# A change to a kernel

A Trainium2 kernel in Tile. Each change is traced through the code before it is run; then its result is given, and at the end why.

## The inputs

From the reference program:

~~~python
D_MODEL = 1024
BATCH = 1
SEQ = 512
DEPTH = 1
ROPE_THETA = 500000.0
POS_OFFSET_MAX = 4096
MLA_HEADS = 8
MLA_NOPE = 64
MLA_ROPE = 32
MLA_V = 64
Q_LORA = 256
KV_LORA = 128
ATTN_QBLOCK = 128
MOBA_HEADS = 8
MOBA_HD = 64
MOBA_ROT = MOBA_HD // 4
MOBA_BLOCK = 256
MOBA_TOPK = 3
MOBA_QCHUNK = 128
MIX_WIDTH = MLA_HEADS * MLA_V + MOBA_HEADS * MOBA_HD
IN_COLS = Q_LORA + KV_LORA + MLA_ROPE + 3 * MOBA_HEADS * MOBA_HD
N_EXPERTS = 32
MOE_TOPK = 4
D_FF = 1024
SWIGLU_LIMIT = 7.0
SWIGLU_ALPHA = 1.702
MOE_BLOCK = 128
DN_ALPHA = (2.0 * DEPTH) ** 0.25
DN_BETA = (8.0 * DEPTH) ** -0.25
kernel_name = 'hymba_mla_moba_gptoss_deepnorm'
~~~

The reference program's inputs, by name, type and shape:

~~~text
x: float32 [1, 512, 1024]
positions: int32 [1, 512]
w_in: float32 [1, 1024, 1952]
q_a_norm: float32 [1, 256]
w_q_b: float32 [1, 256, 768]
kv_a_norm: float32 [1, 128]
w_kv_b: float32 [1, 128, 1024]
w_o: float32 [1, 1024, 1024]
ln1_g: float32 [1, 1024]
ln1_b: float32 [1, 1024]
w_router: float32 [1, 1024, 32]
b_router: float32 [1, 32]
w_gate: float32 [1, 32, 1024, 1024]
b_gate: float32 [1, 32, 1024]
w_up: float32 [1, 32, 1024, 1024]
b_up: float32 [1, 32, 1024]
w_down: float32 [1, 32, 1024, 1024]
b_down: float32 [1, 32, 1024]
ln2_g: float32 [1, 1024]
ln2_b: float32 [1, 1024]
~~~

## The kernel

This version passes the check below. Parts that the changes do not touch are left out, as marked.

~~~python
import math
from contextlib import ExitStack
import numpy as np
import concourse.bass as bass
import concourse.tile as tile
from concourse import mybir
from concourse._compat import with_exitstack
F32 = mybir.dt.float32
F32R = mybir.dt.float32r
BF16 = mybir.dt.bfloat16
I32 = mybir.dt.int32
AF = mybir.ActivationFunctionType
ALU = mybir.AluOpType
AX = mybir.AxisListType
PSUM = bass.MemoryType.PSUM
DRAM = bass.MemoryType.DRAM
P = 128
T = 512
NT = T // P
D = 1024
KD = D // P
E = 32
FF = 1024
DN_ALPHA = 2.0 ** 0.25
# ... lines 25 to 27 left out
NBMAX = 64
# ... lines 29 to 38 left out
        off = sum(c.shape[1] for c in cols)
# ... lines 40 to 43 left out
    put("iota", np.tile(np.arange(T)[None, :], (P, 1)))
# ... lines 45 to 77 left out
def kernel_body(ctx: ExitStack, tc: tile.TileContext, a: dict, out: bass.AP, dbg=None):
    nc = tc.nc
    dbg = dbg or {}
    V, S, G, PE = nc.vector, nc.scalar, nc.gpsimd, nc.tensor
    cp = ctx.enter_context(tc.tile_pool(name="cp", bufs=1))
    ring = ctx.enter_context(tc.tile_pool(name="ring", bufs=8))
    dr = ctx.enter_context(tc.tile_pool(name="dr", bufs=1, space=DRAM))
    def rtile(name, dt=F32):
        return ring.tile([P, 4096], dt, tag="ring", name=name)
    NW = CONST.shape[1]
    x1d = dr.tile([T, D], F32, name="x1d")
# ... lines 89 to 92 left out
    xh, xl, xT, wQ, wK, wV, attnT, qmT, kmT = (k8(t_) for t_ in (hxh, hxl, hq, hat, hwk, hwv, hat, hq, hk))
# ... lines 94 to 97 left out
    wo = [t_.rearrange("p (k c) -> p k c", k=4) for t_ in (hwk, hwv)]
# ... lines 99 to 101 left out
    def C(name):
        o, n = _C[name]
        return cst[:, o:o + n]
# ... lines 105 to 107 left out
    identb, cmaskb, ustrb, onesb = (cstb[:, i, :] for i in range(4))
    epst = cp.tile([P, 3], F32, name="epst")
    dumm = epst[:, 2:3]
    tokc = cp.tile([P, NT - 1, 3], BF16, name="tokc")
# ... lines 112 to 126 left out
    ident = C("ident")
# ... lines 128 to 130 left out
    def bank(name):
        return pp.tile([P, 512], F32, tag="b", name=name)
    pE = tc.alloc_tile_pool(name="pE", bufs=1, side="right")
    qkT = pE.tile([P, 8, T], F32, name="qkT")
    vmo = pE.tile([P, NT, 512], F32, name="vmo")
    pB = tc.alloc_tile_pool(name="pB", bufs=1)
# ... lines 137 to 142 left out
    def proj_k(ps, k, h, l, n, ts_=range(NT)):
# ... lines 144 to 154 left out
        for dst, sh, off in ((sn, 0.0, 0.0), (cn, 0.25, math.pi / 2)):
# ... lines 156 to 170 left out
    sins = []
# ... lines 172 to 182 left out
    pjA = [bank(f"pjA{t}") for t in range(NT)]
    tq = trig()
# ... lines 185 to 192 left out
    class Proj:
# ... lines 194 to 198 left out
        def adv(self, n=1):
            for _ in range(n):
                next(self.steps, None)
        def split(self, g):
            if g >= 3 * KD or g in self.spl:
                return
            if g == 2 * KD:
                assert prep_done[0]
                nc.sync.dma_start(wV, a["wB"][2])
            w = (wQ, wK, wV)[g // KD]
            self.spl[g] = wsplit(w[:, g % KD, :], 512, f"s{g}")
# ... lines 210 to 232 left out
        def evac(self, ci, t, ps):
# ... lines 234 to 249 left out
            def tr():
                pt = bank(f"ptok{ci}_{t}")
# ... lines 252 to 255 left out
            self.pend.append(tr)
    pj = Proj()
    lat = pB.tile([P, NT, 416], F32, name="lat")
    latT = pB.tile([P, 3, T], F32, name="latT")
    junk = pB.tile([P, 256], BF16, name="junk")
    ss = pB.tile([P, 2, NT], F32, name="ss")
    kro = pB.tile([P, NT, 4, 32], F32, name="kro")
    krt = pB.tile([P, 4, NT, 16], F32, name="krt")
    SC_A = 1.0 / math.sqrt(96.0)
    pj.split(0)
    pj.split(1)
    for _ in tq:
        pass
    for dst in sins:
        S.activation(dst, dst, AF.Sin)
    for t in range(NT):
        S.activation(junk[:, 0:256], pjA[t][:, 0:256], AF.Square, accum_out=ss[:, 0, t:t + 1])
        S.activation(junk[:, 0:128], pjA[t][:, 256:384], AF.Square, accum_out=ss[:, 1, t:t + 1])
    S.activation(ss[:, 0, :], ss[:, 0, :], AF.Sqrt, scale=1.0 / 256, bias=epst[:, 0:1])
    S.activation(ss[:, 1, :], ss[:, 1, :], AF.Sqrt, scale=1.0 / 128, bias=epst[:, 0:1])
    for t in range(NT):
        S.copy(lat[:, t, 384:416], pjA[t][:, 384:416])
    pj.adv(2)
    V.reciprocal(ss, ss)
    V.tensor_scalar(ss[:, 0, :], ss[:, 0, :], SC_A, None, ALU.mult)
    kx1, kx2 = lat[:, :, 384:400], lat[:, :, 400:416]
    cA, sA = cs[:, 0, :, 0:16], cs[:, 1, :, 0:16]
    for t in range(NT):
        V.tensor_scalar(lat[:, t, 0:256], pjA[t][:, 0:256], ss[:, 0, t:t + 1], None, ALU.mult)
        V.tensor_scalar(lat[:, t, 256:384], pjA[t][:, 256:384], ss[:, 1, t:t + 1], None, ALU.mult)
    pj.adv(3)
    G.tensor_tensor(krt[:, 0], kx1, cA, ALU.mult)
    G.tensor_tensor(krt[:, 1], kx2, sA, ALU.mult)
    G.tensor_tensor(krt[:, 2], kx2, cA, ALU.mult)
    G.tensor_tensor(krt[:, 3], kx1, sA, ALU.mult)
    G.tensor_tensor(kro[:, :, 0, 0:16], krt[:, 0], krt[:, 1], ALU.subtract)
    G.tensor_tensor(kro[:, :, 0, 16:32], krt[:, 2], krt[:, 3], ALU.add)
    G.tensor_copy(kro[:, :, 1:4, :], kro[:, :, 0:1, :].to_broadcast([P, NT, 3, 32]))
    for t in range(NT):
        pt = bank(f"plat{t}")
# ... lines 296 to 300 left out
    pt = bank("pkr")
# ... lines 302 to 307 left out
    for h in range(8):
        if h % 2 == 0:
            ps = bank(f"pkn{h}")
# ... lines 311 to 313 left out
        ps = bank(f"pqm{h}")
# ... lines 315 to 326 left out
        ps = bank(f"pvm{t}")
# ... lines 328 to 332 left out
    class Unit:
# ... lines 334 to 340 left out
        def scores(self):
            pr, i, n, pool, tg = self.pr, self.i, self.n, self.pool, self.tg
            mla = pr < 4
            qs = slice(i * P, (i + 1) * P)
            self.sc = sc = [bank(f"sc{tg}_{s}") for s in range(2)]
            for s in range(2):
                lo = 64 * s
                if mla:
                    PE.matmul(sc[s][:, :n], qmT[0:96, 2 * pr + s, qs], kmT[0:96, 2 * pr + s, :n],
                              start=True, stop=False)
                else:
                    PE.matmul(sc[s][:, :n], qkT[lo:lo + 64, pr - 4, qs], qkT[lo:lo + 64, pr, :n],
                              start=True, stop=False)
            for s in range(2):
                PE.matmul(sc[s][:, i * P:n], identb, cmaskb, start=False, stop=True)
            nmrs = pool.tile([P, 4], F32, tag="nm", name="nm" + tg, bufs=3)
            self.nm, self.rs = nmrs[:, 0:2], nmrs[:, 2:4]
            self.pb = pb0 if self.un % 2 else pool.tile([P, 2, T], F32, tag="pb", name="pb" + tg)
            for s in range(2):
                V.tensor_reduce(self.nm[:, s:s + 1], sc[s][:, :n], AX.X, ALU.max, negate=True)
            for s in range(2):
                S.activation(self.pb[:, s, :n], sc[s][:, :n], AF.Exp, bias=self.nm[:, s:s + 1], scale=1.0,
                             accum_out=self.rs[:, s:s + 1])
        def norm(self):
            n = self.n
            V.reciprocal(self.rs, self.rs)
            for s in range(2):
                V.tensor_scalar(self.pb[:, s, :n], self.pb[:, s, :n], self.rs[:, s:s + 1], None, ALU.mult)
        def trans(self):
            n, i = self.n, self.i
            self.PT = PTb[self.un % 2]
            for s in range(2):
                pt = bank(f"pt{self.tg}_{s}")
                for j in range(i + 1):
                    PE.transpose(pt[:, j * P:(j + 1) * P], self.pb[:, s, j * P:(j + 1) * P], ident)
                if s == 0:
                    V.tensor_copy(self.PT[:, s, 0:n], pt[:, 0:n])
                else:
                    S.copy(self.PT[:, s, 0:n], pt[:, 0:n])
        def av(self):
            pr, i = self.pr, self.i
            pv = bank("av" + self.tg)
            v, hh = (vml, pr) if pr < 4 else (vmo, pr - 4)
            for j in range(i + 1):
                for s in range(2):
                    c0 = (2 * hh + s) * 64
# ... lines 387 to 450 stand in the diff
    pB.release()
    accp = ctx.enter_context(tc.tile_pool(name="accp", bufs=1))
    acc = accp.tile([P, NT, D], F32, name="acc")
    RT = accp.tile([P, NT, 5, E], BF16, name="RT")
    PG = accp.tile([P, NT, 2 * E], F32, name="PG")
    TTr = accp.tile([P, T], F32R, name="TT")
    TT = TTr.bitcast(F32)
    psel = accp.tile([96, E], BF16, name="psel")
    ordi = accp.tile([1, E], I32, name="ordi")
    nbi = accp.tile([1, 1], I32, name="nbi")
    cnt = accp.tile([P, E + 1], F32, name="cnt")
    rank = accp.tile([P, 1], F32, name="rank")
    capc = accp.tile([P, 1], F32, name="capc")
    nbc = accp.tile([P, 1], F32, name="nbc")
# ... lines 465 to 470 stand in the diff
    lng = p2.tile([P, 2, D], F32, name="lng")
    wr = p2.tile([P, KD, E], F32, name="wr")
    bst = [acc[0:96, 2 + i, :] for i in range(2)]
# ... lines 474 to 479 stand in the diff
    nc.sync.dma_start(lng[:, 0, :], a["ln1_g"].partition_broadcast(P))
    nc.sync.dma_start(lng[:, 1, :], a["ln1_b"].partition_broadcast(P))
    nc.sync.dma_start(wr, a["w_router"])
    nc.sync.dma_start(br, a["b_router"].partition_broadcast(P))
    lnb = p2.tile([P, KD], F32, name="lnb")
    nc.sync.dma_start(lnb, a["ln1_bT"])
    load_acc(1)
    def wload(src, e, name, nchunk=1):
        sv = src[e].rearrange("o (p k) f -> p (o k f)", p=P)
        ts = []
        for h in range(2):
            w = rtile(f"{name}{h}")
            n = 4096 // nchunk
            for c in range(nchunk):
                nc.sync.dma_start(w[:, n * c:n * c + n], sv[:, 4096 * h + n * c:4096 * h + n * c + n])
            ts.append(w.rearrange("p (k f) -> p k f", k=4))
        return ts
    e0 = bass.ds(0, 1)
    early = [wload(a["w_gate"], e0, "wg0"), wload(a["w_up"], e0, "wu0")]
# ... lines 499 to 502 left out
    def bias_prep(i):
# ... lines 504 to 506 left out
        G.tensor_tensor(bs[64:96], bs[64:96], b3[64:96, i], ALU.subtract)
        yield
        S.copy(b3[32:64, i], bs[32:64])
        S.copy(b3[64:96, i], bs[64:96])
        G.tensor_tensor(bs[64:96], bs[64:96], b3[64:96, i], ALU.subtract)
        yield
# ... lines 513 to 523 stand in the diff
        for k in range(KD):
            PE.matmul(pb_[:, 0:E], lnb[:, k:k + 1].to_broadcast([P, P]), wr[:, k, :], start=(k == 0),
                      stop=(k == KD - 1))
        V.tensor_tensor(br, br, pb_[:, 0:E], ALU.add)
# ... lines 528 to 538 stand in the diff
        S.activation(nb, mv[:, 1:2], AF.Sqrt, scale=1.0, bias=epst[:, 1:2])
        yield
        for h in range(2):
            hs = slice(512 * h, 512 * h + 512)
# ... lines 543 to 554 stand in the diff
            V.scalar_tensor_tensor(x1[:, hs], z[:, hs], nb, lng[:, 1, hs], ALU.mult, ALU.add)
        nc.sync.dma_start(x1d[t * P:(t + 1) * P, :], x1)
        if "x1" in dbg:
            nc.sync.dma_start(dbg["x1"][t * P:(t + 1) * P, :], x1)
        yield
# ... lines 560 to 567 stand in the diff
        pl2 = bank(f"pl2{t}")
        PE.matmul(pl2[:, 0:E], ls, sel32, start=True, stop=True)
        lg = p2.tile([P, E], F32, tag="lg", name=f"lg{t}")
        V.scalar_tensor_tensor(lg, pl2[:, 0:E], nb, br, ALU.mult, ALU.add)
        if "lg" in dbg:
            nc.sync.dma_start(dbg["lg"][:, t, :], lg)
        mx = p2.tile([P, 8], F32, tag="mx8", name=f"mx8{t}")
        mi = p2.tile([P, 8], mybir.dt.uint32, tag="mi8", name=f"mi8{t}")
        tv = p2.tile([P, 4], F32, tag="tv", name=f"tv{t}")
        ts, nv0 = tsn[:, t, 0:1], tsn[:, t, 1:2]
        mif = p2.tile([P, 4], F32, tag="mif", name=f"mif{t}")
        eq = p2.tile([P, 4, E], F32, tag="eq", name=f"eq{t}")
        V.max(mx, lg)
        if t == NT - 1:
# ... lines 582 to 592 stand in the diff
        V.tensor_tensor(eq, iota[:, 0:E].unsqueeze(1).to_broadcast([P, 4, E]),
                        mif.unsqueeze(2).to_broadcast([P, 4, E]), ALU.is_equal)
        V.tensor_reduce(maskd[:, t, 0, :], eq.rearrange("p k e -> p e k"), AX.X, ALU.max)
        V.tensor_scalar(nv0, mx[:, 0:1], -1.0, None, ALU.mult)
        S.activation(tv, mx[:, 0:4], AF.Exp, bias=nv0, scale=1.0, accum_out=ts)
        S.activation(pg[:, t, 1, :], lg, AF.Exp, bias=nv0, scale=1.0)
        yield
        ppx = bank(f"ppx{t}")
        PE.matmul(ppx[:, 0:E], ustrb, maskd[:, t, 0, :], start=True, stop=(t == 0))
        for t2 in range(t):
# ... lines 603 to 701 stand in the diff
    ip = p3.tile([P, 2], F32, name="ip")
    iz = p3.tile([P, 4], F32, name="iz")
    Yo = [z_.rearrange("p a b -> p (a b)").rearrange("p (a b) -> p a b", a=2) for z_ in Z]
    ipo = iz[:, 0:2]
    def bdown_load():
        b = p3.tile([P, D], F32, tag="xg", name="bds")[0:96]
# ... lines 708 to 710 left out
    def bdown_prep(b):
        S.copy(bd3, b)
        V.tensor_tensor(bd3[32:64], b[32:64], bd3[32:64].bitcast(F32), ALU.subtract)
# ... lines 714 to 730 left out
    def gather(n, ii, ix, large):
# ... lines 732 to 735 left out
        xg = p3.tile([P, D], F32, tag="xg", name=f"xg{n}")
        G.indirect_dma_start(out=xg[0:Cn], out_offset=None, in_=x1d,
                             in_offset=bass.IndirectOffsetOnAxis(ap=ii[0:Cn], axis=0))
        return xg
    def route_info(n, oh, rhs_t, large):
# ... lines 741 to 746 left out
        V.tensor_reduce(gt[:, 0:nx], xs[:, 0:nx, 2:5], AX.X, ALU.add)
        return ii, ix, gt
    def route(n, oh, rhs_t, large):
        ii, ix, gt = route_info(n, oh, rhs_t, large)
# ... lines 751 to 757 stand in the diff
            for j in range(4):
# ... lines 759 to 783 stand in the diff
                q = (c - lam) % 4
                PE.matmul(ps[32 * c:32 * c + 32, 0:256], ht[:, k, :], wd[k // 4][:, k % 4, q * 256:(q + 1) * 256],
                          start=(k == 0), stop=(k == KD - 1))
    def swi_g1(n, pgt, N):
        g = p3.tile([P, N], F32, tag=f"g{N}", name=f"g{n}")
        sg = p3.tile([P, 512], F32, tag="sg", name=f"sg{n}")[:, 0:N]
        V.tensor_scalar(g, pgt, 7.0, None, ALU.min)
        S.activation(sg, g, AF.Sigmoid, scale=1.702)
        return g, sg
    def swi_g2(g, sg):
        V.tensor_tensor(g, g, sg, ALU.mult)
    def swi_u(n, g, pup, N):
        u = p3.tile([P, 512], F32, tag="sg", name=f"u{n}") if N == 512 else \
            p3.tile([P, N], F32, tag=f"u{N}", name=f"u{n}")
# ... lines 798 to 800 left out
    class Combine:
        def __init__(self, pair, grp, t, first):
            self.pair, self.grp, self.t, self.first = pair, grp, t, first
        def prep(self):
            ts_ = slice(self.t * P, (self.t + 1) * P)
# ... lines 806 to 833 left out
        ts_ = slice(t * P, (t + 1) * P)
# ... lines 835 to 854 left out
        pt = ps_tr(f"pht{n}")
# ... lines 856 to 859 left out
    nop2 = lambda: None
    def step_small(n, par, xt, sel, wg, wu, wd, ix, gt, cbs, pre=nop2, mid=nop2):
# ... lines 862 to 866 left out
        g, sg = swi_g1(n, pg_, 512)
# ... lines 868 to 877 left out
        pu_ = ps_gu(f"pu{n}")
# ... lines 879 to 886 left out
            cbs[3].mm()
            cbs[3].add()
# ... lines 889 to 901 stand in the diff
        swi_g2(g, sg)
        mid()
        gz, sgz = swi_g1(f"z{n}", pgz[:, 0:256], 256)
        pu_ = ps_gu(f"pu{n}")
        puz = ps_gu(f"puz{n}")
# ... lines 907 to 912 stand in the diff
        hT = transpose_h(n, h)
        mat32(puz[:, 0:256], xt, wu, sel, b3[:, 1, :], range(KD - 1, KD))
        mid2()
        h32 = swi_u(f"z{n}", gz, puz[:, 0:256], 256)
        pd = ps_gu(f"pd{n}")
        mat64(pd, hT, wd, None, None, par, range(0, 4))
        hT3 = p3.tile([P, KD, 32], F32, tag="hT3", name=f"hT3{n}")
        pt = ps_tr(f"pht3{n}")
# ... lines 921 to 952 left out
        t2 = ob[:, 1152:1152 + NBMAX]
# ... lines 954 to 957 left out
        on = ob[0:32, 1700:1700 + P]
# ... lines 959 to 973 left out
        ps = ps_tr("ovs").rearrange("p a b -> p (a b)")
# ... lines 975 to 977 left out
        V.tensor_scalar(t2, ind, C("eid"), None, ALU.mult)
# ... lines 979 to 1029 left out
        wg = wload(a["w_gate"], es, f"wg{s}")
        us, ds = ([rtile(f"{n}{s}{h}") for h in range(2)] for n in ("wu", "wd"))
# ... lines 1032 to 1052 left out
    lam_of, nl = {}, 0
    for s in range(E):
        if LARGE[s]:
# ... lines 1056 to 1062 stand in the diff
        scr_off[0] += n
        return scr[0:rows, o:o + n]
    pbk = sct(2 * E)
    pcol = sct(E, E)
    def prep_counts():
        pc = bank("pc")
        for t in range(NT):
            PE.matmul(pc[:, 0:E], onesb, maskd[:, t, 0, :], start=(t == 0), stop=(t == NT - 1))
        for t in range(NT):
            PE.matmul(pc[:, E:E + 1], maskd[:, t].rearrange("p a e -> p (a e)"), onesb[:, 0:1],
                      start=(t == 0), stop=(t == NT - 1))
        ptt = bank("ptt")
        for t in range(NT):
            PE.transpose(ptt[:, t * P:(t + 1) * P], pg[:, t].rearrange("p a e -> p (a e)"), ident)
        V.tensor_copy(cnt, pc[:, 0:E + 1])
        krow = sct(E)
        kcol = sct(1)
        V.scalar_tensor_tensor(krow, cnt[:, 0:E], 32.0, C("keyrow"), ALU.mult, ALU.add)
        V.scalar_tensor_tensor(kcol, cnt[:, E:E + 1], 32.0, C("keycol"), ALU.mult, ALU.add)
        S.copy(TTr, ptt)
        gtj = sct(E)
        V.tensor_scalar(gtj, krow, kcol, None, ALU.is_gt)
        V.tensor_reduce(rank, gtj, AX.X, ALU.add)
        V.tensor_scalar(psel, C("seqrow")[0:96], rank[0:96], None, ALU.is_equal)
# ... lines 1087 to 1093 stand in the diff
        V.tensor_copy(ordi, po[0:1, 0:E])
        ppg = bank("ppg").rearrange("p (t c) -> p t c", t=NT)[:, :, 0:2 * E]
        for t in range(NT):
            PE.matmul(ppg[:, t, :], TT[:, t * P:(t + 1) * P], pbk, start=True, stop=True)
        V.tensor_copy(PG, ppg)
        gs = PG[:, :, E:2 * E]
        gr = p3.tile([P, NT, E], F32, tag="g256", name="gr")
        V.tensor_copy(RT[:, :, 2, :], gs)
        V.tensor_tensor(gr, gs, RT[:, :, 2, :], ALU.subtract)
        V.tensor_copy(RT[:, :, 3, :], gr)
        V.tensor_tensor(gr, gr, RT[:, :, 3, :], ALU.subtract)
        V.tensor_copy(RT[:, :, 4, :], gr)
    pl_ = PG[:, :, E - 1]
    nonm, memb, nbb = sct(NT), sct(NT // 2).bitcast(BF16), sct(1, E).bitcast(BF16)[:, 0:1]
    def late_prep():
        V.tensor_scalar(capc, rank, float(NLARGE), 32.0, ALU.is_lt, ALU.mult)
# ... lines 1110 to 1115 stand in the diff
        V.tensor_copy(nbb, nbc[0:E])
        V.tensor_scalar(memb, pl_, 0.0, None, ALU.is_ge)
        V.tensor_scalar(nonm, pl_, 0.0, None, ALU.is_lt)
    def late_pe():
        pn = bank("pn")
        PE.matmul(pn[0:1, 0:1], nbb, onesb[0:E, 0:1], start=True, stop=True)
        V.tensor_copy(nbi, pn[0:1, 0:1])
        pe = bank("plr")
        for t in range(NT):
            PE.matmul(pe[:, t:t + 1], ustrb, memb[:, t:t + 1], start=True, stop=(t == 0))
            for t2 in range(t):
                PE.matmul(pe[:, t:t + 1], onesb, memb[:, t2:t2 + 1], start=False, stop=(t2 == t - 1))
        for t in range(NT):
            PE.matmul(pe[:, 8:9], onesb, memb[:, t:t + 1], start=(t == 0), stop=(t == NT - 1))
        ex, off = sct(NT + 1), sct(NT)
        tk_ = C("tokid")
        V.tensor_copy(ex[:, 0:NT], pe[:, 0:NT])
        V.tensor_copy(ex[:, NT:NT + 1], pe[:, 8:9])
        V.tensor_tensor(off, tk_[:, 0:NT], tk_[:, NT:2 * NT], ALU.add)
        V.tensor_scalar(off, off, ex[:, NT:NT + 1], None, ALU.add)
        V.scalar_tensor_tensor(off, ex[:, 0:NT], -2.0, off, ALU.mult, ALU.add)
        V.tensor_tensor(off, off, nonm, ALU.mult)
        V.tensor_tensor(pl_, ex[:, 0:NT], off, ALU.add)
    outv = out.rearrange("t (h d) -> (t h) d", h=2)
    lnv = {}
    def ln2_stats(t):
        st = p3.tile([P, 2, 6], F32, tag="lnst", name=f"lnst2{t}", bufs=2)
        mv = p3.tile([P, 2], F32, tag="lnmv", name=f"lnmv2{t}", bufs=4)
        nb = p3.tile([P, 2], F32, tag="lnnb", name=f"lnnb2{t}", bufs=4)
# ... lines 1145 to 1149 left out
    def ln2_apply(t, mode, later=None):
        mv, nb = lnv[t]
# ... lines 1152 to 1154 left out
        for h in range(2):
            hs = slice(512 * h, 512 * h + 512)
# ... lines 1157 to 1185 left out
        g, sg = swi_g1(n, pg_, 512)
# ... lines 1187 to 1218 left out
        pu_ = ps_gu(f"pu{n}")
# ... lines 1220 to 1243 left out
        S.activation(sd, dl, AF.Sqrt, scale=1.0, bias=epst[:, 1:2])
# ... lines 1245 to 1248 left out
        G.indirect_dma_start(out=outv, out_offset=bass.IndirectOffsetOnAxis(ap=idx, axis=0), in_=res, in_offset=None)
# ... lines 1250 to 1252 left out
    def redo(nv):
# ... lines 1254 to 1257 left out
        for t in range(NT):
# ... lines 1259 to 1262 left out
            for c in range(2):
                av = acc[:, t, c * 512:(c + 1) * 512]
                V.scalar_tensor_tensor(av, av, oh[:, T + t:T + t + 1], cb[c], ALU.mult, ALU.add)
        overflow(nv)
        S.activation(dumm, epst[:, 0:1], AF.Sqrt)
        for t in range(NT):
            ln2_stats(t)
            ln2_apply(t, "AA")
# ... lines 1271 to 1277 stand in the diff
    ohs = {}
    for s in range(E):
        if s == 0:
            weights[1] = (next1[0], wload(a["w_up"], e1, "wu1"), wload(a["w_down"], e1, "wd1"))
        elif s + 2 < E:
# ... lines 1283 to 1286 left out
        wg, wu, wd = weights.pop(s)
        xg, ix, gt = routed.pop(s, (None, None, None))
        def ld(s=s):
# ... lines 1290 to 1293 left out
        def oh_(s=s):
            if s + 2 < E:
                ohs[s + 2] = roh(s + 2)
                if s + 2 == E - 1:
                    G.tensor_copy(ohf, ohs[s + 2][:, :, 0:64])
        lam = lam_of.get(s)
        args = (xts.pop(s), psel[:, s:s + 1], wg, wu, wd, ix, gt)
        if s == 0:
            def mid0():
# ... lines 1303 to 1312 stand in the diff
            if s == E - 2:
                ixp = ix
            step_small(s, s % 2, *args, queue, oh_, ld)
# ... lines 1316 to 1378 left out
~~~

## The check

Each version is built for the chip and then run in the instruction-level simulator with its race detector on. The run must end, and the outputs must be finite and agree with the reference within bounds. A version can fail by a data race, a semaphore race, a deadlock, NaN or inf, wrong values, a read of memory that it has not written, or a refusal by the build. The simulator fills memory that was never written with NaN and refuses most reads of bytes that still belong to an earlier tile. Tile gives a tile its slot at its first write; tiles of one tag take their slots in the order in which the code first writes them, while other ready work may be reordered; a deadlock over slots is found when the kernel is built.

## Change 1, to the kernel above

~~~diff
--- before.py
+++ after.py
@@ -387,64 +387,39 @@
                     PE.matmul(pv[64 * s:64 * s + 64, 0:P], v[:, j, c0:c0 + 64],
                               self.PT[:, s, j * P:(j + 1) * P], start=(j == 0), stop=(j == i))
             S.copy(attnT[:, pr, i * P:(i + 1) * P], pv[:, 0:P])
-            if pr >= 4:
-                moba_av[i] += 1
     pipe = [None, None]
-    def run_units(units, fill, flush=False):
-        for u in units + ([None, None] if flush else []):
+    def run_units(units, fill):
+        for u in units:
             p1, p2_ = pipe
-            if u is not None:
-                u.scores()
+            u.scores()
             if p1 is not None:
                 p1.trans()
             fill(u, 0)
             if p2_ is not None:
                 p2_.av()
-            if u is not None:
-                u.norm()
+            u.norm()
             fill(u, 1)
             pipe[:] = [u, p1]
     seqB = [(pr, i) for i in range(NT) for pr in range(4)] + [(pr, 0) for pr in range(4, 8)]
-    mix_pos = [0]
     mixps = {}
-    moba_av = [0] * NT
-    mix_seq = [(0, k) for k in range(KD)] + [(1, k) for k in range(4)] + [(NT - 1, k) for k in range(4)]
-    mix_seq += [(1, k) for k in range(4, KD)] + [(2, k) for k in range(KD)] + [(NT - 1, 4)]
-    def mix_step():
-        if mix_pos[0] == len(mix_seq):
-            return False
-        t, k = mix_seq[mix_pos[0]]
-        if k >= 4 and moba_av[t] < 4:
-            return False
-        mix_pos[0] += 1
-        last = t == NT - 1
-        if k == 0 or (last and k == 4):
-            mixps[t] = [bank(f"mx{t}{k}{h}") for h in range(2)]
+    def mix(t, k):
+        if k == 0:
+            mixps[t] = [bank(f"mx{t}{h}") for h in range(2)]
         ps = mixps[t]
-        ts_ = slice(t * P, (t + 1) * P)
         for h in range(2):
             hs = slice(512 * h, 512 * h + 512)
-            for kk in range(4, KD) if last and k >= 4 else (k,):
-                PE.matmul(ps[h], attnT[:, kk, ts_], wo[kk // 4][:, kk % 4, hs],
-                          start=(kk == 0 or (last and kk == 4)), stop=(kk == KD - 1 or (last and kk == 3)))
-            if last and k >= 4:
-                z = acc[:, t, hs]
-                V.tensor_tensor(z, z, ps[h], ALU.add)
-                ln3(h)
-            elif k == KD - 1 or (last and k == 3):
+            PE.matmul(ps[h], attnT[:, k, t * P:(t + 1) * P], wo[k // 4][:, k % 4, hs], start=(k == 0),
+                      stop=(k == KD - 1))
+            if k == KD - 1:
                 z = acc[:, t, hs]
                 V.scalar_tensor_tensor(z, z, DN_ALPHA, ps[h], ALU.mult, ALU.add)
-        return True
-    def mix_to(n):
-        while mix_pos[0] < n and mix_step():
-            pass
     def bfill(u, w):
         if u.pr >= 4 or u.i == 3:
             pj.adv(100)
             while pj.pend:
                 pj.pend.pop(0)()
-            if u.pr >= 4 and w:
-                mix_to(min(3, u.pr - 3))
+            if u.pr >= 4 and w and u.pr < 7:
+                mix(0, u.pr - 4)
         else:
             pj.adv(1)
     run_units([Unit(pr, i, pB) for pr, i in seqB], bfill)
@@ -465,6 +440,9 @@
     b3 = accp.tile([96, 2, FF], BF16, name="b3")
     br = accp.tile([P, E], F32, name="br")
     tsn = accp.tile([P, NT, 2], F32, name="tsn")
+    xgA = accp.tile([P, KD, 96], F32, name="xgA")
+    v0 = accp.tile([P, 6], F32, name="v0")
+    sel0 = accp.tile([96, 1], BF16, name="sel0")
     maskd = accp.tile([P, NT, 4, E], BF16, name="maskd")
     pg = accp.tile([P, NT, 4, E], F32, name="pg")
     p2 = tc.alloc_tile_pool(name="p2", bufs=1)
@@ -474,6 +452,31 @@
     for i, nm_ in enumerate(("b_gate", "b_up")):
         for r in range(3):
             nc.sync.dma_start(bst[i][32 * r:32 * r + 32, :], a[nm_])
+    def ps_gu(name):
+        return bank(name)
+    def ps_tr(name):
+        return bank(name).rearrange("p (a b) -> p a b", a=4)
+    def ps_cb(name):
+        return [bank(f"{name}c{c}") for c in range(2)]
+    def mat64(ps, xt, w, sel, brow, rot=0, ks=range(KD), st=True):
+        for k in ks:
+            for c in range(2):
+                hf = c ^ rot
+                PE.matmul(ps[64 * c:64 * c + 64, :], xt[:, k, 0:64], w[k // 4][:, k % 4, hf * 512:(hf + 1) * 512],
+                          start=(st and k == 0), stop=(k == KD - 1 and brow is None))
+        if brow is not None and ks[-1] == KD - 1:
+            for c in range(2):
+                PE.matmul(ps[64 * c:64 * c + 64, :], sel.to_broadcast([96, 64]), brow[:, c * 512:(c + 1) * 512],
+                          start=False, stop=True)
+    def mat32(o, xt, w, sel, brow, ks=range(KD)):
+        for k in ks:
+            for c in range(4):
+                PE.matmul(o[32 * c:32 * c + 32, :], xt[:, k, 64:96], w[k // 4][:, k % 4, c * 256:(c + 1) * 256],
+                          start=(k == 0), stop=False)
+        if ks[-1] == KD - 1:
+            for c in range(4):
+                PE.matmul(o[32 * c:32 * c + 32, :], sel.to_broadcast([96, 32]), brow[:, c * 256:(c + 1) * 256],
+                          start=False, stop=True)
     def load_acc(t):
         nc.sync.dma_start(acc[:, t, :], a["x"][t * P:(t + 1) * P, :])
     load_acc(0)
@@ -513,11 +516,12 @@
         S.copy(b3[64:96, i], bs[64:96])
         yield
     iota = C("iota")
-    oh0 = [qkT[:, t, 0:48].bitcast(BF16) for t in range(NT - 1)]
-    ohx = qkT[:, NT - 1, 0:96]
-    sel32 = qkT[:, 0, 96:128]
-    m0 = qkT[:, 1, 96:97].bitcast(BF16)[:, 0:1]
-    p0 = qkT[:, 1, 100:101]
+    oh0 = p2.tile([P, NT - 1, 64], BF16, name="oh0")
+    ohx = p2.tile([P, 32], F32, name="ohx")
+    sel32 = p2.tile([P, E], F32, name="sel32")
+    m0 = p2.tile([P, 1], BF16, name="m0")
+    p0 = v0[:, 5:6]
+    x1T = qkT[:, 0:4, 0:2 * P]
     x1s = {}
     def router_const():
         pb_ = bank("prc")
@@ -528,11 +532,12 @@
         V.tensor_scalar(sel32, iota[:, 0:E], C("eid"), None, ALU.is_equal)
     def gen_ln(t):
         z = acc[:, t, :]
-        st = p2.tile([P, 2, 6], F32, tag="lnst", name=f"lnst{t}", bufs=2)
+        nst = 4 if t == NT - 1 else 2
+        st = p2.tile([P, 4, 6], F32, tag="lnst", name=f"lnst{t}", bufs=2)[:, 0:nst]
         mv = p2.tile([P, 2], F32, tag="lnmv", name=f"lnmv{t}", bufs=2)
         nb = p2.tile([P, 1], F32, tag="lnnb", name=f"lnnb{t}", bufs=2)
-        for h in range(2):
-            V.bn_stats(st[:, h, :], z[:, h * 512:(h + 1) * 512])
+        for h in range(nst):
+            V.bn_stats(st[:, h, :], z[:, h * D // nst:(h + 1) * D // nst])
             if t == NT - 1:
                 yield
         V.bn_aggr(mv, st)
@@ -543,12 +548,11 @@
             V.scalar_tensor_tensor(z[:, hs], z[:, hs], mv[:, 0:1], lng[:, 0, hs], ALU.subtract, ALU.mult)
         V.reciprocal(nb, nb)
         yield
-        x1T = p2.tile([P, KD, P], F32, tag="x1T", name=f"x1T{t}")
         for h in range(2):
             pt = bank(f"x1p{t}{h}").rearrange("p (j q) -> p j q", j=4)
             for j in range(4):
                 PE.transpose(pt[:, j, :], z[:, (4 * h + j) * P:(4 * h + j + 1) * P], ident)
-            S.copy(x1T[:, 4 * h:4 * h + 4, :], pt)
+            S.copy(x1T[:, 2 * h:2 * h + 2, :], pt.rearrange("p (r j) q -> p r (j q)", r=2))
         x1 = x1s[t] = p2.tile([P, D], F32, tag="x1", name=f"x1_{t}")
         for h in range(2):
             hs = slice(512 * h, 512 * h + 512)
@@ -560,8 +564,8 @@
         pl = bank(f"pl{t}")
         for k in range(KD):
             c = k % 4
-            PE.matmul(pl[32 * c:32 * c + 32, 0:P], wr[:, k, :], x1T[:, k, :], start=(k < 4), stop=(k >= 4))
-        ls = x1T[:, 0, :]
+            PE.matmul(pl[32 * c:32 * c + 32, 0:P], wr[:, k, :], x1T[:, k // 2, k % 2 * P:k % 2 * P + P], start=(k < 4), stop=(k >= 4))
+        ls = x1T[:, 0, 0:P]
         V.tensor_copy(ls, pl[:, 0:P])
         S.activation(z, x1, AF.Copy, scale=DN_ALPHA)
         yield
@@ -582,11 +586,9 @@
             V.tensor_tensor(m0, lg[:, 0:1], mx[:, 3:4], ALU.is_ge)
             yield
             ppx0 = bank("ppx0")
-            PE.matmul(ppx0[:, 0:1], ustrb, m0, start=True, stop=False)
-            for t2 in range(t):
-                PE.matmul(ppx0[:, 0:1], onesb, maskd[:, t2, 0, 0:1], start=False, stop=(t2 == t - 1))
+            PE.matmul(ppx0[:, 0:1], ustrb, m0, start=True, stop=True)
             V.scalar_tensor_tensor(p0, ppx0[:, 0:1], 1.0, m0, ALU.add, ALU.mult)
-            V.tensor_scalar(ohx, iota[:, 1:97], p0, None, ALU.is_equal)
+            V.tensor_scalar(ohx, iota[:, 1:33], p0, None, ALU.is_equal)
             yield
         V.max_index(mi, mx, lg)
         V.tensor_copy(mif, mi[:, 0:4])
@@ -603,99 +605,143 @@
             PE.matmul(ppx[:, 0:E], onesb, maskd[:, t2, 0, :], start=False, stop=(t2 == t - 1))
         V.scalar_tensor_tensor(pg[:, t, 3, :], ppx[:, 0:E], 1.0, maskd[:, t, 0, :], ALU.add, ALU.mult)
         if t < NT - 1:
-            V.tensor_scalar(oh0[t], iota[:, 1:97], pg[:, t, 3, 0:1], None, ALU.is_equal)
+            V.tensor_scalar(oh0[:, t, :], iota[:, 1:65], pg[:, t, 3, 0:1], None, ALU.is_equal)
         if t == NT - 2:
             yield
         V.tensor_scalar(pg[:, t, 3, :], pg[:, t, 3, :], -1.0, None, ALU.add)
+        pos0, va, vb = pg[:, t, 3, 0:1], v0[:, 2:3], v0[:, 3:4]
+        if t < NT - 1:
+            V.tensor_scalar(va, pos0, 64.0, 32.0, ALU.is_ge, ALU.mult)
+            V.tensor_tensor(pos0, pos0, va, ALU.add)
+        else:
+            V.tensor_scalar(va, p0, 33.0, v0[:, 1:2], ALU.is_ge, ALU.mult)
+            V.tensor_scalar(vb, p0, 0.5, 64.0, ALU.is_ge, ALU.mult)
+            V.scalar_tensor_tensor(va, va, p0, vb, ALU.add, ALU.add)
+            V.tensor_scalar(pos0, va, -1.0, None, ALU.add)
         V.tensor_copy(maskd[:, t, 1:4, :], maskd[:, t, 0:1, :].to_broadcast([P, 3, E]))
         V.reciprocal(ts, ts)
         V.scalar_tensor_tensor(pg[:, t, 0, :], pg[:, t, 1, :], ts, maskd[:, t, 0, :], ALU.mult, ALU.mult)
         V.tensor_copy(pg[:, t, 1:3, :], pg[:, t, 0:1, :].to_broadcast([P, 2, E]))
         yield
     lns = [gen_ln(t) for t in range(NT)]
-    def ln3(h):
-        next(lns[NT - 1])
     bq = (x_ for i in range(2) for x_ in bias_prep(i))
-    MIX_AT = [[4, 5, 6, 7, 8, 9, 10, 11], [12, 13, 14, 18, 20, 21, 22, 23], [24, 24, 24, 27, 28, 28, 28, 28]]
-    LN_AT = {(1, 5): 0, (1, 7): 0, (2, 0): 0, (2, 1): 0, (2, 3): 0,
-             (2, 5): 1, (2, 7): 1, (3, 0): 1, (3, 1): 1, (3, 3): 1,
-             (3, 5): 2, (3, 6): 2, (3, 7): 2}
+    wd0 = []
+    wdv = a["w_down"][e0].rearrange("o (p k) f -> p (o k f)", p=P)
+    e1 = bass.ds(1, 1)
+    w64 = bank
+    def load_d0(h):
+        wd0.append(rtile(f"wd0{h}"))
+        nc.sync.dma_start(wd0[h], wdv[:, 4096 * h:4096 * h + 4096])
+    def ln(t, n=1):
+        for _ in range(n):
+            next(lns[t])
+    def act_1_7():
+        for _ in bq:
+            pass
+        load_acc(2)
+        load_acc(3)
+    FILL = {
+        (1, 0): [(mix, 0, 3)], (1, 1): [(mix, 0, 4)], (1, 2): [(mix, 0, 5)],
+        (1, 3): [(mix, 0, 6), (mix, 0, 7), (ln, 0)], (1, 4): [(mix, 1, 0)], (1, 5): [(mix, 1, 1), (ln, 0)],
+        (1, 6): [(router_const,), (mix, 1, 2)], (1, 7): [(mix, 1, 3), (ln, 0), (act_1_7,)],
+        (2, 0): [(mix, 1, 4), (ln, 0)], (2, 1): [(mix, 1, 5), (ln, 0)], (2, 2): [(mix, 1, 6)],
+        (2, 3): [(mix, 1, 7), (ln, 1), (ln, 0)], (2, 4): [(mix, 2, 0)], (2, 5): [(mix, 2, 1), (ln, 1)],
+        (2, 6): [(mix, 2, 2)], (2, 7): [(mix, 2, 3), (ln, 1)],
+        (3, 0): [(mix, 2, 4), (ln, 1)], (3, 1): [(mix, 2, 5), (ln, 1)], (3, 2): [(mix, 2, 6)],
+        (3, 3): [(mix, 2, 7), (ln, 2), (ln, 1)], (3, 4): [(ln, 2)], (3, 5): [(mix, 3, 0), (ln, 2)],
+        (3, 6): [(mix, 3, 1), (ln, 2)], (3, 7): [(mix, 3, 2), (ln, 2)],
+    }
+    def run_fill(fs):
+        for f, *args_ in fs:
+            f(*args_)
     def cfill(u, w):
-        if u is None:
-            if w == 0:
-                next(lns[2])
-            return
         q = 2 * (u.pr - 4) + w
-        mix_to(MIX_AT[u.i - 1][q])
         if u.i == 1:
-            if q == 6:
-                router_const()
             next(bq, None)
-            if q == 7:
-                for _ in bq:
-                    pass
-                load_acc(2)
-                load_acc(3)
-        t = LN_AT.get((u.i, q))
-        if t is not None:
-            next(lns[t], None)
-            if (u.i, q) in ((1, 5), (2, 5), (3, 5)):
-                next(lns[t], None)
-    run_units([Unit(pr, i, p2) for i in range(1, NT) for pr in range(4, 8)], cfill, True)
+        run_fill(FILL[u.i, q])
+    run_units([Unit(pr, i, p2) for i in range(1, NT) for pr in range(4, 8)], cfill)
     def gather_early():
         px0 = bank("px0")
         for t in range(NT - 1):
-            PE.matmul(px0[0:96, 0:3], oh0[t], tokc[:, t, :], start=(t == 0), stop=(t == NT - 2))
-        i0 = p2.tile([96, 2], F32, name="i0")
-        ii0 = p2.tile([96, 1], I32, name="ii0")
-        V.tensor_reduce(i0[:, 0:1], px0[0:96, 0:2], AX.X, ALU.add)
-        V.tensor_copy(ii0, i0[:, 0:1])
-        V.tensor_copy(i0[:, 1:2], px0[0:96, 2:3])
-        xg0 = p2.tile([P, 2, T], F32, tag="pb", name="xg0").rearrange("p a b -> p (a b)")
-        G.indirect_dma_start(out=xg0[0:96], out_offset=None, in_=x1d[0:(NT - 1) * P, :],
+            PE.matmul(px0[0:64, 0:2], oh0[:, t, :], tokc[:, t, 0:2], start=(t == 0), stop=(t == NT - 2))
+        for t in range(NT - 1):
+            PE.matmul(px0[:, 8:9], onesb, maskd[:, t, 0, 0:1], start=(t == 0), stop=(t == NT - 2))
+        i0 = p2.tile([64, 1], F32, name="i0")
+        ii0 = p2.tile([64, 1], I32, name="ii0")
+        V.tensor_reduce(i0, px0[0:64, 0:2], AX.X, ALU.add)
+        V.tensor_copy(ii0, i0)
+        xg = p2.tile([P, 2, T], F32, tag="pb", name="xg0").rearrange("p a b -> p (a b)")
+        G.indirect_dma_start(out=xg[0:64], out_offset=None, in_=x1d[0:(NT - 1) * P, :],
                              in_offset=bass.IndirectOffsetOnAxis(ap=ii0, axis=0))
-        return xg0, i0
-    xg0, i0 = gather_early()
+        V.tensor_copy(v0[:, 0:1], px0[:, 8:9])
+        V.tensor_scalar(v0[:, 1:2], v0[:, 0:1], -64.0, 0.0, ALU.add, ALU.max)
+        return xg
+    def rows64(xg):
+        xv = xg.rearrange("n (p k) -> n k p", k=KD)
+        for h in range(2):
+            pt = ps_tr(f"pxg0{h}")
+            for j in range(4):
+                PE.transpose(pt[:, j, 0:64], xv[0:64, 4 * h + j, :], ident[0:64, 0:64])
+            if h == 0:
+                S.copy(xgA[:, 0:4, 0:64], pt[:, :, 0:64])
+            else:
+                V.tensor_copy(xgA[:, 4:8, 0:64], pt[:, :, 0:64])
+    u7, u6 = pipe
+    mix(3, 3)
+    load_d0(0)
+    u7.trans()
+    ln(2)
+    xg0 = gather_early()
+    mix(3, 4)
+    u6.av()
     for _ in lns[2]:
         pass
-    early.append(wload(a["w_down"], e0, "wd0"))
+    mix(3, 5)
+    u7.av()
+    load_d0(1)
+    early.append([t_.rearrange("p (k f) -> p k f", k=4) for t_ in wd0])
     S.activation(dumm, epst[:, 0:1], AF.Sqrt)
-    S.activation(xg0[0:96], xg0[0:96], AF.Copy, scale=i0[:, 1:2])
     if "attnT" in dbg:
         nc.sync.dma_start(dbg["attnT"], attnT)
-    mix_to(KD * NT)
-    e1 = bass.ds(1, 1)
-    x0v = xg0.rearrange("n (p k) -> n k p", k=KD)
-    pxg = [bank(f"pxg0{h}").rearrange("p (a b) -> p a b", a=4) for h in range(2)]
-    for k in range(KD):
-        PE.matmul(pxg[k // 4][:, k % 4, 0:96], x0v[0:96, k, :], ident[0:96, 0:96], start=(k % 4 == 0),
-                  stop=False)
-    next(lns[3])
-    next(lns[3])
+    rows64(xg0)
+    for c in range(4):
+        hs = slice(256 * c, 256 * c + 256)
+        ps = mixps[3][c // 2][:, 256 * (c % 2):256 * (c % 2) + 256]
+        for k in (6, 7):
+            PE.matmul(ps, attnT[:, k, 3 * P:4 * P], wo[1][:, k % 4, hs], start=False, stop=(k == 7 and c % 2 == 1))
+        z = acc[:, 3, hs]
+        V.scalar_tensor_tensor(z, z, DN_ALPHA, ps, ALU.mult, ALU.add)
+        ln(3)
+    V.tensor_scalar(sel0, C("eid")[0:96], 0.0, None, ALU.is_equal)
+    pg0 = bank("pg0")
+    def g64(*ks):
+        mat64(pg0, xgA, early[0], sel0, b3[:, 0, :], ks=ks)
+    ln(3, 2)
+    S.activation(dumm, epst[:, 0:1], AF.Exp)
     G.tensor_copy(RT[:, :, 0, :], tk[:, 0:NT].unsqueeze(2).to_broadcast([P, NT, E]))
     G.tensor_copy(RT[:, :, 1, :], tk[:, NT:].unsqueeze(2).to_broadcast([P, NT, E]))
-    next(lns[3])
+    g64(0, 1, 2)
+    ln(3)
     next1 = [wload(a["w_gate"], e1, "wg1")]
-    next(lns[3])
+    g64(3)
+    ln(3)
+    g64(4)
+    ln(3)
+    g64(5)
+    ln(3)
+    g64(6)
     x3v = x1s[NT - 1].rearrange("n (p k) -> n k p", k=KD)
-    next(lns[3])
-    next(lns[3])
+    px3 = bank("px3")
     for k in range(KD):
-        PE.matmul(pxg[k // 4][:, k % 4, 0:96], x3v[:, k, :], ohx, start=False, stop=(k % 4 == 3))
+        PE.matmul(px3[:, 32 * k:32 * k + 32], x3v[:, k, :], ohx, start=(k == 0), stop=(k == KD - 1))
+    S.copy(xgA[:, :, 64:96], px3[:, 0:256].rearrange("p (k n) -> p k n", k=KD))
+    g64(7)
     for _ in lns[3]:
         pass
     p2.release()
     pE.release()
     p3 = ctx.enter_context(tc.tile_pool(name="p3", bufs=1))
-    xgT0 = p3.tile([P, KD, 96], F32, tag="xgT", name="xgT0", bufs=2)
-    for h in range(2):
-        S.copy(xgT0[:, 4 * h:4 * h + 4, :], pxg[h][:, :, 0:96])
-    def ps_gu(name):
-        return bank(name)
-    def ps_tr(name):
-        return bank(name).rearrange("p (a b) -> p a b", a=4)
-    def ps_cb(name):
-        return [bank(f"{name}c{c}") for c in range(2)]
+    xgB = p3.tile([P, KD, 96], F32, name="xgB")
     bd3 = p3.tile([96, D], F32R, name="bd3")
     Y = [p3.tile([P, 2, 512], F32R, name=f"Y{i}") for i in range(2)]
     Z = [p3.tile([P, 4, 256], F32R, name=f"Z{i}") for i in range(2)]
@@ -751,7 +797,7 @@
         return gather(n, ii, ix, large), ix, gt
     def load_x(n, xg, large):
         Cn = 96 if large else 64
-        xgT = p3.tile([P, KD, 96], F32, tag="xgT", name=f"xgT{n}", bufs=2)
+        xgT = (xgA, xgB)[n % 2]
         xv = xg.rearrange("n (p k) -> n k p", k=KD)
         for h in range(2):
             pt = ps_tr(f"pxg{n}{h}")
@@ -759,25 +805,6 @@
                 PE.transpose(pt[:, j, 0:Cn], xv[0:Cn, 4 * h + j, :], ident[0:Cn, 0:Cn])
             S.copy(xgT[:, 4 * h:4 * h + 4, 0:Cn], pt[:, :, 0:Cn])
         return xgT
-    def mat64(ps, xt, w, sel, brow, rot=0, ks=range(KD), st=True):
-        for k in ks:
-            for c in range(2):
-                hf = c ^ rot
-                PE.matmul(ps[64 * c:64 * c + 64, :], xt[:, k, 0:64], w[k // 4][:, k % 4, hf * 512:(hf + 1) * 512],
-                          start=(st and k == 0), stop=(k == KD - 1 and brow is None))
-        if brow is not None and ks[-1] == KD - 1:
-            for c in range(2):
-                PE.matmul(ps[64 * c:64 * c + 64, :], sel.to_broadcast([96, 64]), brow[:, c * 512:(c + 1) * 512],
-                          start=False, stop=True)
-    def mat32(o, xt, w, sel, brow, ks=range(KD)):
-        for k in ks:
-            for c in range(4):
-                PE.matmul(o[32 * c:32 * c + 32, :], xt[:, k, 64:96], w[k // 4][:, k % 4, c * 256:(c + 1) * 256],
-                          start=(k == 0), stop=False)
-        if ks[-1] == KD - 1:
-            for c in range(4):
-                PE.matmul(o[32 * c:32 * c + 32, :], sel.to_broadcast([96, 32]), brow[:, c * 256:(c + 1) * 256],
-                          start=False, stop=True)
     def matd32(ps, ht, wd, lam, ks):
         for k in ks:
             for c in range(4):
@@ -889,13 +916,12 @@
         pd = ps_gu(f"pd{n}")
         mat64(pd, hT, wd, None, None, par)
         emit_y(pd, ix, gt, par, Y, ip)
-    def step_large(n, par, lam, xt, sel, wg, wu, wd, ig, pre, mid, mid2, h0=nop2, mid3=nop2, mid4=nop2, end=nop2):
+    def step_large(n, par, lam, xt, sel, wg, wu, wd, ig, pre, mid, mid2, mid3=nop2, mid4=nop2, end=nop2):
         pre()
         pg_ = ps_gu(f"pg{n}")
         pgz = ps_gu(f"pgz{n}")
         mat64(pg_, xt, wg, sel, b3[:, 0, :], ks=range(0, 4))
         mat32(pgz[:, 0:256], xt, wg, sel, b3[:, 0, :], range(0, 4))
-        h0()
         mat64(pg_, xt, wg, sel, b3[:, 0, :], ks=range(4, KD))
         g, sg = swi_g1(n, pg_, 512)
         mat32(pgz[:, 0:256], xt, wg, sel, b3[:, 0, :], range(4, KD))
@@ -907,6 +933,8 @@
         mat64(pu_, xt, wu, sel, b3[:, 1, :], ks=range(0, 4))
         mat32(puz[:, 0:256], xt, wu, sel, b3[:, 1, :], range(0, 4))
         mat64(pu_, xt, wu, sel, b3[:, 1, :], ks=range(4, KD))
+        large_tail(n, par, lam, xt, sel, g, gz, sgz, pu_, puz, wu, wd, ig, mid2, mid3, mid4, end)
+    def large_tail(n, par, lam, xt, sel, g, gz, sgz, pu_, puz, wu, wd, ig, mid2, mid3, mid4, end):
         swi_g2(gz, sgz)
         h = swi_u(n, g, pu_, 512)
         mat32(puz[:, 0:256], xt, wu, sel, b3[:, 1, :], range(4, KD - 1))
@@ -1056,7 +1084,7 @@
             lam_of[s] = nl
             nl += 1
     bds = bdown_load()
-    scr = p3.tile([P, KD, 96], F32, tag="xgT", name="scr", bufs=2).rearrange("p a b -> p (a b)")
+    scr = xgB.rearrange("p a b -> p (a b)")
     scr_off = [0]
     def sct(n, rows=P):
         o = scr_off[0]
@@ -1087,7 +1115,6 @@
         V.tensor_scalar(pcol, C("seqrow")[0:E], rank[0:E], None, ALU.is_equal)
         V.tensor_scalar(pbk, C("seqblk"), rank, None, ALU.is_equal)
         V.tensor_tensor(TTr[64:96], ptt[64:96], TT[64:96], ALU.subtract)
-        bdown_prep(bds)
     def prep_tables():
         po = bank("po")
         PE.matmul(po[0:1, 0:E], C("eid")[0:E, :], pcol, start=True, stop=True)
@@ -1110,6 +1137,14 @@
         V.tensor_scalar(capc, capc, 64.0, None, ALU.add)
         ov = sct(1)
         V.tensor_tensor(ov, cnt[:, E:E + 1], capc, ALU.subtract)
+        d0, e0m = sct(1), sct(1)
+        V.tensor_tensor(d0, cnt[:, 0:1], v0[:, 0:1], ALU.subtract)
+        V.tensor_scalar(d0, d0, -32.0, 0.0, ALU.add, ALU.max)
+        V.tensor_tensor(d0, d0, v0[:, 1:2], ALU.add)
+        V.tensor_tensor(d0, d0, cnt[:, 0:1], ALU.subtract)
+        V.tensor_scalar(e0m, C("eid"), 0.0, None, ALU.is_equal)
+        V.tensor_scalar(d0, d0, 96.0, e0m, ALU.add, ALU.mult)
+        V.tensor_tensor(ov, ov, d0, ALU.add)
         nbj = sct(8)
         V.tensor_scalar(nbj, C("j64"), ov, None, ALU.is_lt)
         V.tensor_reduce(nbc, nbj, AX.X, ALU.add)
@@ -1271,7 +1306,7 @@
     ohf = p3.tile([P, NT, 64], F32, name="ohf")
     routed = {}
     weights = {0: early}
-    xts = {0: xgT0}
+    xts = {0: xgA}
     ig0 = []
     queue = []
     grp_ready = []
@@ -1303,10 +1338,21 @@
                 routed[1] = rstep(1, roh(1))
                 ohs[0] = roh(0)
             def mid30():
+                bdown_prep(bds)
                 ig0.extend(route_info(0, ohs.pop(0), lambda t: RT[:, t, :, 0], True))
                 late_prep()
                 oh_()
-            step_large(s, 0, 0, *args[:5], ig0, nop2, prep_tables, mid0, prep_counts, mid30, ld, late_pe)
+            pu_, puz, pgz = ps_gu("pu0"), ps_gu("puz0"), ps_gu("pgz0")
+            mat64(pu_, xgA, wu, sel0, b3[:, 1, :], ks=range(0, 2))
+            mat32(pgz[:, 0:256], xgA, wg, sel0, b3[:, 0, :])
+            g, sg = swi_g1(0, pg0, 512)
+            prep_counts()
+            mat64(pu_, xgA, wu, sel0, b3[:, 1, :], ks=range(2, KD))
+            swi_g2(g, sg)
+            gz, sgz = swi_g1("z0", pgz[:, 0:256], 256)
+            prep_tables()
+            mat32(puz[:, 0:256], xgA, wu, sel0, b3[:, 1, :], range(0, 4))
+            large_tail(0, 0, 0, xgA, sel0, g, gz, sgz, pu_, puz, wu, wd, ig0, mid0, mid30, ld, late_pe)
         elif s == E - 1:
             step_last(*args)
         elif lam is None:
~~~

### Trace

1. The hunks, in order.
- `run_units` loses its flush and `mix_step` becomes `mix(t, k)` (banks `mx{t}{h}`, `acc`, `attnT`, `wo`).
- `accp` gains `xgA`, `v0`, `sel0`. `mat64` and `mat32` move up.
- `oh0`, `ohx`, `sel32`, `m0` leave `qkT` for `p2`. `x1T` becomes `qkT[:, 0:4, 0:256]`.
- `gen_ln` takes four statistics for t=3, and the expert 0 positions are renumbered through `v0`.
- `FILL` replaces `MIX_AT`. The tail after the units is rewritten (`load_d0`, `gather_early`, `rows64`, `g64`, `px3`).
- `xgB` replaces tag `xgT`, and `scr` becomes a view of `xgB`.
- `step_large` is split into `large_tail`. `bdown_prep` moves into `mid30`, and `late_prep` gains `d0` and `e0m`. Step 0 is written out.

2. Is `attnT` complete before each `mix`? Unit n-2 is averaged between fill 0 and fill 1 of unit n. At (1,3), u=(5,1) with w=1, `(7,0).av()` has just been issued, so `mix(0, 7)` is in order. At (2,3) and (3,3) the pattern repeats. For t=3, (5,3) is averaged inside (7,3), while `u6.av()` and `u7.av()` precede the k=6,7 loop. The final `pipe` is [u7, u6] and u6 was already transposed. Complete in every case.

3. Generator counts. t=0 yields 6 times: (1,3), (1,5), (1,7), (2,0), (2,1), (2,3), six calls. t=1 likewise has six. t=2 yields 7: five in FILL, then `ln(2)` stops after `oh0[:, 2, :]`, which `gather_early` reads. t=3 yields 12. The four quarter loops take 1 to 4, each running `bn_stats` on the 256 columns just written. `ln(3, 2)` reaches normalisation, and the next `ln(3)` calls write x1, then `pl`, `m0`, `ohx`. `px3` reads `ohx` after the tenth call. The counts agree.

4. Does `x1T` destroy queries? The first write is at (1,7), w=1, after `scores` of (7,1). Columns 0:256 of blocks 0-3 are queries of i=0 and 1; later units read 256:384 and 384:512, and keys sit in blocks 4-7. The reshape `"p (r j) q -> p r (j q)"` puts k at block k//2, column 128*(k%2), as the router matmul reads it. Tile orders the reuse inside one tile. Closed by `qs = slice(i * P, (i + 1) * P)`.

5. PSUM bits. `px0[:, 8:9]` with start clears the bank's bits after the first group is complete; the data stays, as the Trainium skill's PSUM page says that only bits are cleared. `px3` starts once at k=0, and the later disjoint columns overwrite. The quarter loop adds onto `mx3` columns whose bits are set. It reads quarter 0 before any stop, and that page says that hardware allows a synchronised read in mid-group. `g64` starts at k=0 for both halves and adds the bias only when `ks[-1] == 7`. Arithmetic is sound.

6. Expert 0 numbering. Tiles 0-2 keep 0..63 and move ≥64 up by 32. Tile 3: p0=1 gives 64, p0=32 gives 95, p0=33 gives 96 + max(n-64, 0); p0=0 gives -1. These are contiguous. `v0[:, 1:2]` is written in `gather_early`, before t=3's last stage. `d0` makes the overflow count equal to `v0[1]` + max(n3-32, 0). `sel0` needs rows 0, 32 and 64; `sel32`, which sums the four router quadrants, already needs `eid` to be p mod 32. Holds.

7. Ring slots. `load_d0(0)` follows `mix(3, 3)`, the last reader of `wo[0]`. `load_d0(1)` follows `u7.av()`. `next1` follows the last reads of `wo[1]` and `attnT`. The placement of `PTb` is left out, but nothing printed contradicts the order. Space: `xgA`, `v0` and `sel0` add about 3.1 KiB, while `p2` loses 4 KiB of `x1T` and gains under 1 KiB; `p3` trades one `xgT` slot. Small growth.

8. Slots of `p3`, whose default is one buffer. `bds` has tag "xg" and is read by `bdown_prep`, now in `mid30`. `mid0` comes before it, and `rstep(1, ...)` presumably gathers into a new "xg" tile. Does that close a cycle? The gather waits for `bds` to be released, and the release waits for an S copy and a V subtract that do not need the gather. The S copy and the V subtract are on other engines than the gather and may pass it, so this inversion alone need not lock.

9. Tag "g256". The old order ran `mid()`, that is `prep_tables`, before `gz, sgz = swi_g1(...)`. The new order calls `gz, sgz = swi_g1("z0", pgz[:, 0:256], 256)` and then `prep_tables()`, where `gr = p3.tile([P, NT, E], F32, tag="g256", name="gr")`. So `gr` cannot be written until the last read of `gz`. The first read is `swi_g2(gz, sgz)`; a later one is `h32 = swi_u(f"z{n}", gz, ...)`, after `mid2()`.

10. Does anything before that last read need `gr`? `RT[:, :, 3, :]` and `RT[:, :, 4, :]` come from `gr`, and route 1 in `mid0` needs all five columns of RT in a bank of tag "b". Banks are first written in code order, so `pd0` and `pht30` must follow the route bank. If `swi_u` forms its result in g, as `swi_g2` does with `V.tensor_tensor(g, g, sg, ALU.mult)`, then the transposes into `pht30` read `gz`. The cycle is then: `gr` waits for `gz`, `gz` for `pht30`, `pht30` for the route bank, and that for RT and `gr`. If the result is in u, the last read of `gz` is a V operation on `puz`, which needs no new bank, and this chain does not close. The lines 798-800 that decide are left out. The shared tag "sg" for u and sg suggests that both are temporaries.

11. `scr` as a view of `xgB`. `nonm`, `memb` and `nbb` take flat columns 96-102, allotted right after `pbk` and `pcol`. `load_x(1)` writes `xgB[:, k, 0:64]` at least, and k=1 covers flat 96-159. The hooks are `mid0, mid30, ld, late_pe`. If `ld` loads xts[1] before `late_pe`, then `memb`, `nbb` and `nonm` hold x values when `late_pe` reads them. Formerly tag `xgT` gave tile 1 the released slot of `xgT0`. The bodies of `ld` and the tail are left out; the names mid4 and end suggest that order. The result would be a wrong `pl_` and a wrong `nbi`.

12. Weighing. The rewritten front part holds in its counts and arithmetic; its read of quarter 0 before any stop is cleared for hardware alone. Two new accesses in step 0 stay open: the "g256" inversion, met at the build, and the scratch in `xgB`, met only when run. Both hang on left-out lines. The build comes first, so a slot deadlock is the leading forecast, with wrong values behind it and a pass still possible if both hidden orders are kind.

Verdict before the run: it deadlocks (chance of passing: 40 in 100).

### Result

The version deadlocked.

~~~text
DeadlockException: Deadlock detected!
Tile gr_2594 (needed by I-2596, InstTensorTensor from kernel.py::1129) is waiting for a slot of tag 'g256' of pool 'p3' (bufs=1); all of that tag's slots are held by gz0_2581.
Tile wd11_2493 (needed by I-2494, InstDMACopy from kernel.py::497) is waiting for a slot of tag 'ring' of pool 'ring' (bufs=8); all of that tag's slots are held by wd00_2261, wd01_2329, wd10_2491, wg10_2395, wg11_2397, wu01_1606, wu10_2487, wu11_2489.
If the tiles on a line above must be live at the same time, raise bufs= for their tag or give some of them another tag.
  line 1421, in kernel: with _tile.TileContext(nc) as tc:
~~~

## Why change 1 failed

Another version passed the same check. Against the failing version (the hunks that bear on the fault; 9 others are left out):

~~~diff
--- before.py
+++ after.py
@@ -1124,14 +1132,15 @@
             PE.matmul(ppg[:, t, :], TT[:, t * P:(t + 1) * P], pbk, start=True, stop=True)
         V.tensor_copy(PG, ppg)
         gs = PG[:, :, E:2 * E]
-        gr = p3.tile([P, NT, E], F32, tag="g256", name="gr")
+        gr = sct(NT * E).rearrange("p (t e) -> p t e", t=NT)
         V.tensor_copy(RT[:, :, 2, :], gs)
         V.tensor_tensor(gr, gs, RT[:, :, 2, :], ALU.subtract)
         V.tensor_copy(RT[:, :, 3, :], gr)
         V.tensor_tensor(gr, gr, RT[:, :, 3, :], ALU.subtract)
         V.tensor_copy(RT[:, :, 4, :], gr)
     pl_ = PG[:, :, E - 1]
-    nonm, memb, nbb = sct(NT), sct(NT // 2).bitcast(BF16), sct(1, E).bitcast(BF16)[:, 0:1]
+    lp = p3.tile([P, 20], F32, name="lp")
+    nonm, memb, nbb = lp[:, 0:4], lp[:, 4:6].bitcast(BF16), lp[0:E, 6:7].bitcast(BF16)[:, 0:1]
     def late_prep():
         V.tensor_scalar(capc, rank, float(NLARGE), 32.0, ALU.is_lt, ALU.mult)
         V.tensor_scalar(capc, capc, 64.0, None, ALU.add)
@@ -1162,7 +1171,7 @@
                 PE.matmul(pe[:, t:t + 1], onesb, memb[:, t2:t2 + 1], start=False, stop=(t2 == t - 1))
         for t in range(NT):
             PE.matmul(pe[:, 8:9], onesb, memb[:, t:t + 1], start=(t == 0), stop=(t == NT - 1))
-        ex, off = sct(NT + 1), sct(NT)
+        ex, off = lp[:, 8:8 + NT + 1], lp[:, 16:20]
         tk_ = C("tokid")
         V.tensor_copy(ex[:, 0:NT], pe[:, 0:NT])
         V.tensor_copy(ex[:, NT:NT + 1], pe[:, 8:9])
~~~

Tag 'g256' of pool 'p3' has one slot, and the message puts `gr` behind `gz0`. In the changed step 0, `gz, sgz = swi_g1("z0", pgz[:, 0:256], 256)` runs before `prep_tables()`. `swi_g1` allocates `g` with tag `f"g{N}"`, so `gz` takes the slot at `V.tensor_scalar(g, pgt, 7.0, None, ALU.min)`. `gr` in `prep_tables` has the same tag, and its first write, I-2596, is the first subtract. The slot comes free only after `large_tail` has run `h32 = swi_u(f"z{n}", gz, puz[:, 0:256], 256)`, which the code writes after `gr`.

In the passing kernel `step_large` called `mid()`, that is `prep_tables`, before `gz` was made.

The message does not print the edge that keeps the last read of `gz0` behind `gr`. `wu01` is still held, so the `up` products of expert 0 with `wu[1]` had likely not all been ordered. `swi_u` reads the result of those products. The `wd11` line names a full ring and is likely a consequence.

The deciding rule is that with one slot for a tag, handed out at first write in code order, the build deadlocks when the holder's last read cannot be ordered before the next tile's first write; the slot part comes from the check's text and the message. The repair takes `gr` from `sct(NT * E)`, so it asks for no 'g256' slot. That removes the wait itself and is a cure.

On a chip. The build stops while the instructions are being ordered, so no program exists and nothing reaches a chip.

The trace in hindsight. The forecast was right. Step 9 decided it by setting `gr` behind `gz`. One phrase there is false: "The first read is `swi_g2(gz, sgz)`"; `swi_g1` itself reads it first, in `S.activation(sg, g, AF.Sigmoid, scale=1.702)`. Step 7's "about 3.1 KiB" is 3072 + 24 + 2 = 3098 bytes of data, 3.03 KiB before padding. Step 10 guessed at left-out lines. Its chain through `pht30` is not shown by the message, and the held `wu01` points to a stall likely before `h32`. Step 8's tag "xg" is absent from the message. Step 11 also rests on left-out lines and stays not run. The passing version moves `nonm`, `memb`, `nbb`, `ex` and `off` into `lp`, out of `xgB`.

To carry over. When a change reorders calls that allocate from a one-buffer tag, list every tile of that tag in the new code order and check that each holder's last read can be ordered before the next tile's first write. Tags built from a size, such as `f"g{N}"`, must be expanded to find the sharers.
